# A change to a kernel

A Trainium2 kernel in Tile for eight cores. Each change is traced through the code before it is run; then its result is given, and at the end why.

## The inputs

From the reference program:

~~~python
D_MODEL = 1024
BATCH = 1
SEQ = 1024
DEPTH = 2
CTX_LEN = 256
GRID_W = 64
N_MIXERS = 3
MIXER_POOL = 0
MIXER_ATTN = 1
MIXER_RET = 2
POOL_WINDOWS = (2, 4, 8, 16)
POOL_GROUP = D_MODEL // 4
ATTN_HEADS = 8
ATTN_KV_HEADS = 2
ATTN_HEAD_DIM = D_MODEL // ATTN_HEADS
ATTN_GROUP = ATTN_HEADS // ATTN_KV_HEADS
Q_BLOCK = 128
ROPE_THETA = 10000.0
RET_HEADS = 4
RET_DK = D_MODEL // RET_HEADS
RET_DV = 2 * D_MODEL // RET_HEADS
RET_CHUNK = 128
D_FF = 2816
CONV_WIDTH = 3
EPS = 1e-6
kernel_name = 'hybrid_pool_gqa_retention_convffn_dit'
_drawn_inputs = setup_float32
def setup_float32(seed: int = 0) -> dict:
    key = jax.random.key(0)
    ks = jax.random.split(key, 22)
    n_pool, n_attn, n_ret = _layer_counts()
    d = D_MODEL
    def nrm(k, shape):
        return jax.random.normal(k, shape, jnp.float32)
    def w(k, shape, fan_in, gain=1.0):
        return nrm(k, shape) * (gain * fan_in ** -0.5)
    def ones_noise(k, shape):
        return 1.0 + 0.05 * nrm(k, shape)
    decay_base = jnp.asarray(np.log(2.0 ** (5 + np.arange(RET_HEADS)) - 1.0).astype(np.float32))
    return {
        'x': nrm(ks[0], (BATCH, SEQ, d)),
        'c': nrm(ks[1], (BATCH, d)),
        'ctx': nrm(ks[2], (BATCH, CTX_LEN, d)),
        'c_ctx': nrm(ks[3], (d,)),
        'ada_w': w(ks[4], (DEPTH, d, 6 * d), d, 0.5),
        'ada_b': 0.01 * nrm(ks[5], (DEPTH, 6 * d)),
        'norm_w': ones_noise(ks[6], (DEPTH, 2, d)),
        'pool_w': w(ks[7], (n_pool, 4, POOL_GROUP, POOL_GROUP), POOL_GROUP),
        'pool_b': 0.01 * nrm(ks[8], (n_pool, d)),
        'pool_scale': ones_noise(ks[9], (n_pool, d)),
        'attn_w_qkv': w(ks[10], (n_attn, d, (ATTN_HEADS + 2 * ATTN_KV_HEADS) * ATTN_HEAD_DIM), d),
        'attn_q_gain': ones_noise(ks[11], (n_attn, ATTN_HEAD_DIM)),
        'attn_k_gain': ones_noise(ks[12], (n_attn, ATTN_HEAD_DIM)),
        'attn_w_o': w(ks[13], (n_attn, ATTN_HEADS * ATTN_HEAD_DIM, d), ATTN_HEADS * ATTN_HEAD_DIM),
        'ret_w_in': w(ks[14], (n_ret, d, 2 * RET_HEADS * RET_DK + 2 * RET_HEADS * RET_DV), d),
        'ret_decay_logit': decay_base[None, None, :] + 0.1 * nrm(ks[15], (n_ret, 2, RET_HEADS)),
        'ret_gn_w': ones_noise(ks[16], (n_ret, RET_HEADS * RET_DV)),
        'ret_w_out': w(ks[17], (n_ret, RET_HEADS * RET_DV, d), RET_HEADS * RET_DV),
        'ffn_w_up': w(ks[18], (DEPTH, d, 2 * D_FF), d),
        'ffn_conv_w': w(ks[19], (DEPTH, CONV_WIDTH, 2 * D_FF), CONV_WIDTH),
        'ffn_conv_b': 0.01 * nrm(ks[20], (DEPTH, 2 * D_FF)),
        'ffn_w_down': w(ks[21], (DEPTH, D_FF, d), D_FF),
    }
def setup_float32(seed=0):
    import zlib
    import numpy as np
    out = dict(_drawn_inputs(seed))
    spreads = {}
    factors = {'ctx': 8.0,
     'c_ctx': 3.441,
     'ada_b': 3.839,
     'pool_b': 8.0,
     'pool_scale': 3.914,
     'attn_q_gain': 8.0,
     'attn_k_gain': 8.0,
     'ffn_conv_b': 8.0}
    for name, (base, spread) in spreads.items():
        noise = np.random.default_rng([zlib.crc32(name.encode()), seed]).standard_normal(out[name].shape)
        drawn = base * np.exp(spread * noise) if base else spread * noise
        out[name] = __import__('jax').numpy.asarray(drawn.astype(out[name].dtype))
    for name, factor in factors.items():
        out[name] = (out[name] * factor).astype(out[name].dtype)
    return out
def setup_inputs():
    return {k: jnp.asarray(v).astype(jnp.bfloat16) for k, v in setup_float32(0).items()}
~~~

## The kernel

This version passes the check below. Parts that the changes do not touch are left out, as marked.

~~~python
import numpy as np
import ml_dtypes
import concourse.bass as bass
from concourse import mybir
P = 128
D = 1024
KT = 8
R = 8
G8 = [list(range(8))]
FF = 2816
FS = FF // 8
MT = [(0, 128), (128, 128), (256, 96)]
EPS = 1e-6
# ... lines 14 to 16 left out
AX = mybir.AxisListType
BF = mybir.dt.bfloat16
# ... lines 19 to 40 left out
def _rope_tables():
# ... lines 42 to 49 left out
                out[r, p, 1, axis, 0, :] = -np.sin(ang)
                out[r, p, 1, axis, 1, :] = np.sin(ang)
    return out.reshape(R * P, 256)
def kernel(tc, ins, outs):
    nc = tc.nc
    x, ctx, out = ins["x"], ins["ctx"], outs[0]
    pt_d = nc.inline_tensor(_pool_tables(), name="pooltab")
    rp_d = nc.inline_tensor(_rope_tables(), name="ropetab")
# ... lines 58 to 64 stand in the diff
        wp = es.enter_context(tc.sbuf_pool(name="wp", bufs=1))
        wk = es.enter_context(tc.sbuf_pool(name="wk", bufs=1))
        ps = es.enter_context(tc.psum_pool(name="ps", bufs=1))
# ... lines 68 to 73 stand in the diff
        def bank(shape, dt=F32, at=None):
            if at is None:
                at = ring["banks"][ring["i"] % len(ring["banks"])]
                ring["i"] += 1
            nb[0] += 1
            return ps.tile(shape, dt, name=f"bk{nb[0]}", offset=2048 * at)
        sp, ac = nc.sync, nc.scalar
        def after(later, earlier):
            tc.add_manual_dep(later.ins, earlier.ins.name, mybir.DependencyInfo(mybir.DependencyClass.Sync, mybir.DependencyReason.DATA), reason="load order")
        rows_c = pre.tile([16, P], BF, name="rows_c")
        sp.dma_start(out=rows_c[0:8, :], in_=ins["c"][0].rearrange("(k p) -> k p", p=P))
        ac.dma_start(out=rows_c[8:16, :], in_=ins["c_ctx"].rearrange("(k p) -> k p", p=P))
        ident = cst.tile([P, P], BF, name="ident")
        ac.dma_start(out=ident[:], in_=id_d[:, :])
        wa0 = pre.tile([P, KT, 640], BF, name="wa0")
        for c0, cn in ((0, 384), (384, 256)):
# ... lines 90 to 100 left out
        sp.dma_start(out=rows1[0:96, :], in_=ins["ada_b"].rearrange("l (t p) -> (l t) p", p=P))
        sp.dma_start(out=rows1[96:128, :], in_=ins["norm_w"].rearrange("l j (t p) -> (l j t) p", p=P))
        rows2 = pre.tile([16, P], BF, name="rows2")
        sp.dma_start(out=rows2[0:8, :], in_=ins["pool_b"].rearrange("l (t p) -> (l t) p", p=P))
        sp.dma_start(out=rows2[8:16, :], in_=ins["pool_scale"].rearrange("l (t p) -> (l t) p", p=P))
# ... lines 106 to 108 left out
        sp.dma_start(out=pw[:], in_=ins["pool_w"][0].rearrange("g (k p) n -> p g k n", p=P))
        rowsv = pre.tile([16, FS], BF, name="rowsv")
        for av in range(2):
# ... lines 112 to 114 left out
        wdn = [wp.tile([P, 3, D], BF, name=f"wdn{l}") for l in range(2)]
        wqkv = wp.tile([P, KT, 1536], BF, tag="wq", name="wqkv")
        wo = wp.tile([P, KT, D], BF, tag="wo", name="wo")
        wa1 = wp.tile([P, KT, 768], BF, tag="wx", name="wa1")
        def load_up(l):
            r = []
            for av in range(2):
                r.append(sp.dma_start(
                    out=wup[l][:, :, av, :],
                    in_=ins["ffn_w_up"][l][:, bass.ds(pid_sp * FS + av * FF, FS)].rearrange("(k p) n -> p k n", p=P),
                ))
            return r
        def load_dn(l):
            return [
                sp.dma_start(
                    out=wdn[l][:, 0:2, :],
                    in_=ins["ffn_w_down"][l][bass.ds(pid_sp * FS, 256), :].rearrange("(i p) n -> p i n", p=P),
                ),
                sp.dma_start(out=wdn[l][0:96, 2, :], in_=ins["ffn_w_down"][l][bass.ds(pid_sp * FS + 256, 96), :]),
            ]
        ones = cst.tile([P, P], BF, name="ones")
# ... lines 136 to 147 left out
        def rsqrt(y, src, c1, c0, np_, n, tag):
            hv = wk.tile([P, 64], F32, tag="nr_h" + tag, bufs=2, name="hv")
            t = wk.tile([P, 64], F32, tag="nr_t" + tag, bufs=2, name="nt")
            w = wk.tile([P, 64], F32, tag="nr_w" + tag, bufs=2, name="nw")
            h_, t_, w_ = hv[0:np_, 0:n], t[0:np_, 0:n], w[0:np_, 0:n]
            nc.vector.tensor_scalar(h_, src, 0.5 * c1, 0.5 * c0, ALU.mult, ALU.add)
            nc.vector.tensor_scalar(y.bitcast(I32), h_.bitcast(I32), -0.5, float(0x5F3759DF - (1 << 22)), ALU.mult, ALU.add)
            nc.vector.tensor_tensor(t_, y, y, ALU.mult)
            nc.vector.tensor_tensor(t_, t_, h_, ALU.mult)
            nc.vector.scalar_tensor_tensor(w_, t_, 5.0 / 3.0, t_, ALU.subtract, ALU.mult)
            nc.vector.scalar_tensor_tensor(y, w_, 1.25, y, ALU.add, ALU.mult)
# ... lines 159 to 161 left out
        def gather(dst, src, pat, stream, sizes=None):
            with tc.collective(replica_groups=G8, shared_outs=[dst], sems=1, stream=stream) as cc:
                inc = cc.remote_dma_broadcast_einops(dst, src, remote_sem=cc.sems[0], repeat=pat, sizes=sizes)
                cc.wait_inc(cc.sems[0], inc, acquire=[dst])
        def alltoall(dst, src, pat, stream):
            with tc.collective(replica_groups=G8, shared_outs=[dst], sems=1, stream=stream) as cc:
                inc = cc.remote_dma_broadcast_einops(dst, src, remote_sem=cc.sems[0], rearrange=pat)
                cc.wait_inc(cc.sems[0], inc, acquire=[dst])
        def bc(ap2, n):
            return ap2.unsqueeze(2).to_broadcast([P, 8, n])
        def col(ap, b):
            return ap[:, :, 1 if b == 2 else 0]
# ... lines 174 to 182 left out
        def ada_mm(wa, nt, nm):
            pa = bank([P, nt, 2])
            for t in range(nt):
                for k in range(KT):
                    nc.tensor.matmul(pa[:, t, :], wa[:, k, t * P : (t + 1) * P], cT[:, :, k], start=(k == 0), stop=(k == KT - 1))
            mine = cst.tile([P, nt, 2], F32, name=nm + "m")
            return mine, nc.vector.tensor_copy(mine[:], pa[:])
# ... lines 190 to 196 left out
        BN = [64, 64, 32]
        hA = [pre.tile([P, 8, n], BF, name=f"hA{b}") for b, n in enumerate(BN)]
        xT = [cst.tile([P, 8, n], F32, name=f"xT{b}") for b, n in enumerate(BN)]
        pps = {}
# ... lines 201 to 218 left out
        ORDER = (2, 0, 1)
# ... lines 220 to 232 left out
        t2 = bank([P, 16], BF)
        nc.tensor.transpose(t2[:], rows2[:], ident[0:16, 0:16])
        nc.vector.tensor_copy(v2[:], t2[:])
        tv = bank([P, 3, 16], BF)
        for i, (f0, mp) in enumerate(MT):
# ... lines 238 to 243 left out
        def modA(eng, dst, scv, l, j):
            eng.scalar_tensor_tensor(dst, scv, 1.0, bc(nw15[:, 2 * l + j, :], 2), ALU.add, ALU.mult)
        m0 = cst.tile([P, 40, 2], F32, name="m0")
        A01 = cst.tile([P, 8, 2], F32, name="A01")
        nc.vector.tensor_tensor(m0[:], e0, v1[:, 8:48].unsqueeze(2).to_broadcast([P, 40, 2]), ALU.add)
        modA(nc.vector, A01[:], m0[:, 0:8, :], 0, 0)
        Gs = cst.tile([P, 8, 2], F32, name="Gs")
        Gb = cst.tile([P, 8, 2], F32, name="Gb")
        A02 = cst.tile([P, 8, 2], F32, name="A02")
        B02b = cst.tile([P, 8, 2], BF, name="B02b")
        g02 = cst.tile([P, 8, 2], F32, name="g02")
        nc.gpsimd.tensor_tensor(Gs[:], m0[:, 8:16, :], bc(v2[:, 8:16], 2), ALU.mult)
        nc.gpsimd.tensor_tensor(Gb[:], Gs[:], bc(v2[:, 0:8], 2), ALU.mult)
        def norm_sums(b, sq=None, dts=(0, 8)):
            n = BN[b]
            if sq is None:
# ... lines 260 to 315 stand in the diff
        def taps(l, q0, q1):
            return cvw[:].rearrange("p i (a e) -> p i a e", a=2)[:, :, :, q0:q1]
        def up_bias(l, Bb):
            pb = bank([P, 3, 2, 2])
            for i, (f0, mp) in enumerate(MT):
                for av in range(2):
                    for k in range(KT):
                        nc.tensor.matmul(pb[0:mp, i, av, :], wup[l][:, k, av, f0 : f0 + mp], Bb[:, k, :], start=(k == 0), stop=(k == KT - 1))
            bu = cst.tile([P, 3, 2, 2], F32, name=f"bu{l}")
            nc.vector.memset(bu[:, 2, :, :], 0.0)
            nc.vector.tensor_copy(bu[:, 0:2, :, :], pb[:, 0:2, :, :])
            nc.vector.tensor_copy(bu[0:96, 2, :, :], pb[0:96, 2, :, :])
            bc_ = cst.tile([P, 3, 2, 2], F32, name=f"bc{l}")
            nc.vector.tensor_tensor(bc_[:], bu[:], taps(l, 3 * l + 1, 3 * l + 2).to_broadcast([P, 3, 2, 2]), ALU.mult)
            nc.vector.tensor_tensor(bc_[:], bc_[:], taps(l, 6 + l, 7 + l).to_broadcast([P, 3, 2, 2]), ALU.add)
            return bu, bc_
# ... lines 332 to 347 stand in the diff
            ci = 1 if b == 2 else 0
            u, t0 = (uctx, 0) if b == 2 else (ulat, 512 * b)
            act = wk.tile([P, 3, nt], BF, tag=f"act{nt}", bufs=(2 if nt == 512 else 1), name="act")
            nc_ = [None]
            evs = []
            def finish_pair(i, mp, cv):
                tt = wk.tile([P, 512], BF, tag="tt", bufs=2, name="tt")
                nc.scalar.activation(tt[0:mp, 0:nv], cv[0], ACT.Tanh, scale=0.5)
                nc.gpsimd.tensor_tensor(cv[1], cv[0], cv[1], ALU.mult)
                nc.vector.scalar_tensor_tensor(act[0:mp, i, 0:nv], tt[0:mp, 0:nv], 1.0, cv[1], ALU.add, ALU.mult)
            pend = None
            for i, (f0, mp) in enumerate(MT):
                cv = []
                for av in range(2):
# ... lines 362 to 380 stand in the diff
            finish_pair(*pend)
            return act, evs
        def down(l, b, act, g, stream, dve=(3, 7), hooks={}, halves=False, late=0):
            n = BN[b]
            ci = 1 if b == 2 else 0
            rec = wk.tile([P, R, 8, n], BF, tag="ex", bufs=5, name="rec")
            part = wk.tile([P, R, 8, n], BF, tag="ex", bufs=5, name="part")
            pys = {}
# ... lines 389 to 397 stand in the diff
                    nc.vector.tensor_scalar(part[:, :, dt, :], py[:], g[:, dt, ci : ci + 1], None, ALU.mult)
                else:
                    nc.scalar.activation(part[:, :, dt, :], py[:], ACT.Copy, scale=g[:, dt, ci : ci + 1])
            pieces = ((0, 4), (4, 8)) if halves else ((0, 8),)
            with tc.collective(replica_groups=G8, shared_outs=[rec[:]], sems=len(pieces), stream=stream) as cc:
                waits = []
                for dt in range(8):
                    pys[dt] = bank([P, R, n])
# ... lines 406 to 416 left out
                    if dt + 1 == pieces[len(waits)][1]:
                        d0, d1 = pieces[len(waits)]
                        sem = cc.sems[len(waits)]
                        waits.append((sem, cc.remote_dma_broadcast_einops(rec[:, :, d0:d1, :], part[:, :, d0:d1, :], remote_sem=sem, rearrange="R p S d f -> S p R d f"), d0, d1))
                for sem, inc, d0, d1 in waits:
                    cc.wait_inc(sem, inc, acquire=[rec[:, :, d0:d1, :]])
            return rec
        def fold(b, rec, dts=(0, 8)):
# ... lines 425 to 472 stand in the diff
        A12 = cst.tile([P, 8, 2], F32, name="A12")
        for A_, c0, j in ((A11, 8, 0), (A12, 32, 1)):
            nc.gpsimd.tensor_scalar(A_[:], m1[:, c0 : c0 + 8, :], 1.0, None, ALU.add)
            nc.gpsimd.tensor_tensor(A_[:], A_[:], bc(nw15[:, 2 + j, :], 2), ALU.mult)
        g11 = m1[:, 16:24, :]
        B11 = m1[:, 0:8, :]
        B12b = cst.tile([P, 8, 2], BF, name="B12b")
        nc.gpsimd.tensor_copy(B12b[:], m1[:, 24:32, :])
        g12 = cst.tile([P, 8, 2], F32, name="g12")
        nc.gpsimd.tensor_scalar(g12[:], m1[:, 40:48, :], 0.5, None, ALU.mult)
        wup[1] = wp.tile([P, KT, 2, FS], BF, tag="wx", name="wup1")
        cosq = att.tile([P, 2, P], F32, name="cosq")
        sinq = att.tile([P, 2, P], F32, name="sinq")
        for w in range(2):
            nc.gpsimd.tensor_tensor(cosq[:, w, :], rope[:, 0, :], gains[:, w, :], ALU.mult)
            gs = gains[:, w, :].rearrange("p (a h f) -> p a h f", a=2, h=2)
            rsn = rope[:, 1, :].rearrange("p (a h f) -> p a h f", a=2, h=2)
# ... lines 490 to 495 stand in the diff
        kc = att.tile([P, 64], BF, name="kc")
        kcA = att.tile([P, R, 64], BF, name="kcA")
# ... lines 498 to 689 stand in the diff
            dn = 8 // nh
            d0 = h * dn
            c0, c1 = d0 * P, (d0 + dn) * P
            xb = wk.tile([P, 8, 64], BF, tag="xb", bufs=2, name="xb")
            nc.vector.tensor_tensor(xb[:, 0:dn, :], xT[b][:, d0 : d0 + dn, :], fold(b, rec, (d0, d0 + dn))[:], ALU.add)
            tf = bank([64, dn, P], BF)
            for dt in range(dn):
                nc.tensor.transpose(tf[:, dt, :], xb[:, dt, :], ident[:])
            nc.scalar.copy(fos[b][:, c0:c1], tf[:].rearrange("p a b -> p (a b)"))
        def final_out(b, h, nh, stream):
            dn = 8 // nh
# ... lines 701 to 708 stand in the diff
~~~

## The check

Each version is built for the chip and then run in the instruction-level simulator with its race detector on. The run must end, and the outputs must be finite and agree with the reference within bounds. A version can fail by a data race, a semaphore race, a deadlock, NaN or inf, wrong values, a read of memory that it has not written, or a refusal by the build. The simulator fills memory that was never written with NaN and refuses most reads of bytes that still belong to an earlier tile. Tile gives a tile its slot at its first write; tiles of one tag take their slots in the order in which the code first writes them, while other ready work may be reordered; a deadlock over slots is found when the kernel is built.

## Change 1, to the kernel above

~~~diff
--- before.py
+++ after.py
@@ -58,7 +58,7 @@
     id_d = nc.inline_tensor(np.eye(P, dtype=np.float32).astype(ml_dtypes.bfloat16), name="identtab")
     pid_sp = nc.sync.partition_id()
     pid_act = nc.scalar.partition_id()
-    from contextlib import ExitStack
+    from contextlib import ExitStack, contextmanager
     nb = [0]
     with ExitStack() as es:
         cst = es.enter_context(tc.sbuf_pool(name="cst", bufs=1))
@@ -68,6 +68,19 @@
         pre_es = es.enter_context(ExitStack())
         pre = pre_es.enter_context(tc.sbuf_pool(name="pre", bufs=1))
         pin = tc.keep_in_program_order
+        @contextmanager
+        def strict(*engines):
+            traced = nc.cur_bb.bb.instructions
+            start = len(traced)
+            yield
+            traced = nc.cur_bb.bb.instructions
+            prev = {}
+            for k, i in enumerate(traced):
+                if i.engine in engines:
+                    if k >= start and i.engine in prev:
+                        tc.add_manual_dep(i, prev[i.engine].name, mybir.DependencyInfo(mybir.DependencyClass.NoSync, mybir.DependencyReason.DATA), reason="program order")
+                    prev[i.engine] = i
+        PE_, DV_, AC_ = mybir.EngineType.PE, mybir.EngineType.DVE, mybir.EngineType.Activation
         ring = {"banks": list(range(8)), "i": 0}
         def set_ring(banks):
             ring["banks"], ring["i"] = banks, 0
@@ -260,56 +273,80 @@
                 sq = wk.tile([P, 8, 64], BF, tag="sq", bufs=2, name="sq")
             nc.scalar.activation(sq[:, dts[0] : dts[1], 0:n], xT[b][:, dts[0] : dts[1], :], ACT.Square)
             return sq
-        def norm_scale(b, A, sq, h, B=None, eng=None):
-            n = BN[b]
-            pss = bank([P, n])
+        def n_sums(b, A, sq, at=None):
+            n = BN[b]
+            pss = bank([P, n], at=at)
             for dt in range(8):
-                m_ = nc.tensor.matmul(pss[:], ones[:], sq[:, dt, 0:n], start=(dt == 0), stop=(dt == 7))
-                if dt == 0:
-                    pin(m_)
+                nc.tensor.matmul(pss[:], ones[:], sq[:, dt, 0:n], start=(dt == 0), stop=(dt == 7))
             xa = wk.tile([P, 8, 64], F32, tag="xa", bufs=2, name="xa")
             nc.gpsimd.tensor_tensor(xa[:, :, 0:n], xT[b][:], bc(col(A, b), n), ALU.mult)
+            return pss, xa
+        def n_chain(b, s_):
+            n = BN[b]
             rr = wk.tile([P, 64], F32, tag="rr", bufs=2, name="rr")
-            rsqrt(rr[:, 0:n], pss[:], 1.0 / D, EPS, P, n, "")
-            rb = rr[:, 0:n].unsqueeze(1).to_broadcast([P, 8, n])
+            rsqrt(rr[:, 0:n], s_[0][:], 1.0 / D, EPS, P, n, "")
+            return rr[:, 0:n].unsqueeze(1).to_broadcast([P, 8, n])
+        def n_fin(b, s_, rb, h, B=None, eng=None):
+            n = BN[b]
+            xa = s_[1]
             if B is None:
                 return nc.vector.tensor_tensor(h, xa[:, :, 0:n], rb, ALU.mult)
             nc.vector.tensor_tensor(xa[:, :, 0:n], xa[:, :, 0:n], rb, ALU.mult)
             return eng.tensor_tensor(h, xa[:, :, 0:n], bc(col(B, b), n), ALU.add)
-        def ag_block(b, A, stream):
-            n = BN[b]
-            ha = wk.tile([P, R, 8, n], BF, tag="ex", bufs=5, name="ha")
-            h = wk.tile([P, 8, n], BF, tag=f"h{n}", bufs=2, name="h")
-            ins_ = norm_scale(b, A, norm_sums(b), h[:])
-            gather(ha[:], h[:], "R p k f -> S p R k f", stream)
-            return ha, ins_
-        def pool2(b):
-            n = BN[b]
-            z = bank([P, 8, n])
+        def hbuf(b):
+            n = BN[b]
+            return wk.tile([P, 8, n], BF, tag=f"h{n}", bufs=2, name="h")
+        def exbuf(shape, name):
+            return wk.tile(shape, BF, tag="ex", bufs=5, name=name)
+        def pool_z(b, at):
+            n = BN[b]
+            z = bank([P, 8, n], at=at)
             for g in range(4):
                 for m in range(2):
                     for k in range(2):
                         nc.tensor.matmul(z[:, 2 * g + m, :], pw[:, g, k, m * P : (m + 1) * P], hA[b][:, 2 * g + k, :], start=(k == 0), stop=(k == 1))
+            return z
+        def pool_h(b):
+            nc.vector.tensor_tensor(hA[b][:], pps[b][:], bc(col(A01, b), BN[b]), ALU.mult)
+        def pool_b(b):
+            nc.gpsimd.tensor_tensor(xT[b][:], xT[b][:], bc(col(Gb, b), BN[b]), ALU.add)
+        def pool_s(b, z):
+            n = BN[b]
             tmp = wk.tile([P, 8, 64], F32, tag="tmp", bufs=2, name="tmp")
-            pin(nc.vector.tensor_tensor(tmp[:, :, 0:n], z[:], bc(col(Gs, b), n), ALU.mult))
-            nc.vector.tensor_tensor(xT[b][:], xT[b][:], tmp[:, :, 0:n], ALU.add)
-        has = {}
-        def poolA(b):
-            nc.vector.tensor_tensor(hA[b][:], pps[b][:], bc(col(A01, b), BN[b]), ALU.mult)
-        poolA(2)
-        for b in ORDER:
-            nc.gpsimd.tensor_tensor(xT[b][:], xT[b][:], bc(col(Gb, b), BN[b]), ALU.add)
-            if b == 2:
-                modA(nc.vector, A02[:], m0[:, 24:32, :], 0, 1)
-                poolA(0)
-        nc.gpsimd.tensor_copy(B02b[:], m0[:, 16:24, :])
-        nc.gpsimd.tensor_scalar(g02[:], m0[:, 32:40, :], 0.5, None, ALU.mult)
-        for j, b in enumerate(ORDER):
-            set_ring([0, 1])
-            pool2(b)
-            has[b], ev_h = ag_block(b, A02, f"h{b}")
-            if b == 0:
-                pin(nc.vector.tensor_tensor(hA[1][:], pps[1][:], bc(col(A01, 1), BN[1]), ALU.mult))
+            nc.vector.tensor_tensor(tmp[:, :, 0:n], z[:], bc(col(Gs, b), n), ALU.mult)
+            return tmp
+        def pool_x(b, tmp):
+            nc.vector.tensor_tensor(xT[b][:], xT[b][:], tmp[:, :, 0 : BN[b]], ALU.add)
+        has = {b: exbuf([P, R, 8, BN[b]], "ha") for b in ORDER}
+        h2, h0, h1_ = hbuf(2), hbuf(0), hbuf(1)
+        def ag(b, h):
+            gather(has[b][:], h[:], "R p k f -> S p R k f", f"h{b}")
+        with strict(PE_, DV_, AC_):
+            pool_h(2)
+            z2 = pool_z(2, 0)
+            pool_h(0)
+            z0 = pool_z(0, 1)
+            pool_b(2)
+            pool_b(0)
+            t2 = pool_s(2, z2)
+            pool_x(2, t2)
+            modA(nc.vector, A02[:], m0[:, 24:32, :], 0, 1)
+            sq2 = norm_sums(2)
+            tmp0 = pool_s(0, z0)
+            s2 = n_sums(2, A02, sq2, 2)
+            nc.gpsimd.tensor_copy(B02b[:], m0[:, 16:24, :])
+            rb = n_chain(2, s2)
+            n_fin(2, s2, rb, h2[:])
+            ag(2, h2)
+            pool_x(0, tmp0)
+            sq0 = norm_sums(0)
+            pool_h(1)
+            s0 = n_sums(0, A02, sq0, 3)
+            rb = n_chain(0, s0)
+            n_fin(0, s0, rb, h0[:])
+            ag(0, h0)
+            pool_b(1)
+            nc.gpsimd.tensor_scalar(g02[:], m0[:, 32:40, :], 0.5, None, ALU.mult)
         def convcol(l, q, av, i, mp):
             c0 = 8 * av + (3 * l + q if q < 3 else 6 + l)
             return cvw[0:mp, i, c0 : c0 + 1]
@@ -332,16 +369,18 @@
         def patch(l, act):
             pr = wk.tile([P, 3, 2, 3], F32, tag="pt_p", bufs=1, name="pt_p")
             uv = ulat[:].rearrange("p (i a) t -> p i a t", a=2)[:, :, :, 511:514]
-            nc.vector.tensor_tensor(pr[:], uv, taps(l, 3 * l, 3 * l + 3), ALU.mult)
+            pin(nc.vector.tensor_tensor(pr[:], uv, taps(l, 3 * l, 3 * l + 3), ALU.mult))
             r = wk.tile([P, 3, 2], F32, tag="pt_r", bufs=1, name="pt_r")
-            nc.vector.tensor_reduce(r[:], pr[:], AX.X, ALU.add)
-            nc.vector.tensor_tensor(r[:], r[:], taps(l, 6 + l, 7 + l).squeeze(3), ALU.add)
+            pin(nc.vector.tensor_reduce(r[:], pr[:], AX.X, ALU.add))
+            pin(nc.vector.tensor_tensor(r[:], r[:], taps(l, 6 + l, 7 + l).squeeze(3), ALU.add))
+            yield
             t = wk.tile([P, 3], F32, tag="pt_t", bufs=1, name="pt_t")
-            nc.scalar.activation(t[:], r[:, :, 0], ACT.Tanh, scale=0.5)
-            nc.gpsimd.tensor_tensor(r[:, :, 1], r[:, :, 0], r[:, :, 1], ALU.mult)
-            nc.gpsimd.tensor_scalar(t[:], t[:], 1.0, None, ALU.add)
-            nc.gpsimd.tensor_tensor(act[:, :, 511], t[:], r[:, :, 1], ALU.mult)
-        def up(l, b, ha, bu, hook=None):
+            pin(nc.scalar.activation(t[:], r[:, :, 0], ACT.Tanh, scale=0.5))
+            yield
+            pin(nc.vector.tensor_tensor(r[:, :, 1], r[:, :, 0], r[:, :, 1], ALU.mult))
+            pin(nc.vector.scalar_tensor_tensor(act[:, :, 511], t[:], 1.0, r[:, :, 1], ALU.add, ALU.mult))
+            yield
+        def up(l, b, ha, bu, hook=None, mid={}):
             n = BN[b]
             nt = n * R
             nv = 511 if b == 0 else nt
@@ -362,19 +401,24 @@
                     pu = bank([P, R, n])
                     for k in range(KT):
                         nc.tensor.matmul(pu[0:mp], wup[l][:, k, av, f0 : f0 + mp], ha[:, :, k, :], start=(k == 0), stop=(k == KT - 1))
-                    if callable(bu):
-                        bu = bu()
+                    if (i, av) in mid:
+                        mid[(i, av)]()
                     pf = pu[0:mp].rearrange("p r f -> p (r f)")
                     uu = u[0:mp, 2 * i + av, :]
                     evs.append(nc.scalar.activation(uu[:, 1 + t0 : 1 + t0 + nt], pf, ACT.Identity, bias=bu[0][0:mp, i, av, ci : ci + 1]))
+                    last = hook if i == 2 and av == 1 else None
+                    if last:
+                        next(last)
                     c = wk.tile([P, 512], BF, tag=f"cv{av}", bufs=2, name="cv")
                     o = c[0:mp, 0:nv]
                     nc.scalar.activation(o, pf[:, 0:nv], ACT.Identity, bias=bu[1][0:mp, i, av, ci : ci + 1], scale=convcol(l, 1, av, i, mp))
                     if pend is not None and av == 0:
                         finish_pair(*pend)
-                    if i == 2 and av == 1 and hook:
-                        hook()
+                    if last:
+                        next(last)
                     nc.vector.scalar_tensor_tensor(o, uu[:, t0 : t0 + nv], convcol(l, 0, av, i, mp), o, ALU.mult, ALU.add)
+                    if last:
+                        next(last)
                     nc.vector.scalar_tensor_tensor(o, uu[:, t0 + 2 : t0 + 2 + nv], convcol(l, 2, av, i, mp), o, ALU.mult, ALU.add)
                     cv.append(o)
                 pend = (i, mp, cv)
@@ -389,9 +433,7 @@
             def mm(dt, c0, c1):
                 py = pys[dt][:].rearrange("p r f -> p (r f)")
                 for i, (f0, mp) in enumerate(MT):
-                    m_ = nc.tensor.matmul(py[:, c0:c1], wdn[l][0:mp, i, dt * P : (dt + 1) * P], act[0:mp, i, c0:c1], start=(i == 0), stop=(i == 2), skip_group_check=bool(late))
-                    if i == 0:
-                        pin(m_)
+                    nc.tensor.matmul(py[:, c0:c1], wdn[l][0:mp, i, dt * P : (dt + 1) * P], act[0:mp, i, c0:c1], start=(i == 0), stop=(i == 2), skip_group_check=bool(late))
             def evac(dt):
                 py = pys[dt]
                 if dt in dve:
@@ -425,48 +467,56 @@
             d0, d1 = dts
             psum = bank([P, d1 - d0, BN[b]])
             for r in range(R):
-                m_ = nc.tensor.matmul(psum[:], ident[:], rec[:, r, d0:d1, :], start=(r == 0), stop=(r == R - 1))
-                if r == 0:
-                    pin(m_)
+                nc.tensor.matmul(psum[:], ident[:], rec[:, r, d0:d1, :], start=(r == 0), stop=(r == R - 1))
             return psum
         def fold_add(b, rec, dts=(0, 8)):
             x_ = xT[b][:, dts[0] : dts[1], :]
             nc.vector.tensor_tensor(x_, x_, fold(b, rec, dts)[:], ALU.add)
-        set_ring(list(range(8)))
-        keep = {}
-        def bias0():
-            keep["bu0"] = up_bias(0, B02b)
-            return keep["bu0"]
+        set_ring([0, 1, 2, 3, 4, 5])
+        st = {}
+        def b1_sums():
+            st["s1"] = n_sums(1, A02, st["sq1"], 6)
+            rb = n_chain(1, st["s1"])
+            n_fin(1, st["s1"], rb, h1_[:])
+            ag(1, h1_)
+        with strict(PE_, DV_, AC_):
+            bu0 = up_bias(0, B02b)
+            z1 = pool_z(1, 6)
+            tmp1 = pool_s(1, z1)
+            pool_x(1, tmp1)
+            st["sq1"] = norm_sums(1)
+        with strict(PE_):
+            act2, ev2 = up(0, 2, has[2], bu0, mid={(0, 1): b1_sums})
         pre_es.close()
         att = es.enter_context(tc.sbuf_pool(name="att", bufs=1, reuse_waits="tile"))
-        act2, ev2 = up(0, 2, has[2], bias0)
+        set_ring(list(range(8)))
         for d in load_dn(0):
-            after(d, ev2[2])
-        l1 = sp.dma_start(out=wa1[:], in_=ins["ada_w"][1][:, bass.ds(pid_sp * 768, 768)].rearrange("(k p) n -> p k n", p=P))
-        after(l1, ev2[4])
+            after(d, ev2[4])
         rope = att.tile([P, 2, P], F32, name="rope")
         gains = att.tile([P, 2, P], BF, name="gains")
-        bu0 = keep["bu0"]
-        act0, ev0 = up(0, 0, has[0], bu0)
+        with strict(PE_):
+            act0, ev0 = up(0, 0, has[0], bu0)
+        l1 = sp.dma_start(out=wa1[:], in_=ins["ada_w"][1][:, bass.ds(pid_sp * 768, 768)].rearrange("(k p) n -> p k n", p=P))
+        after(l1, ev0[0])
         for d in (
             sp.dma_start(out=rope[:], in_=rp_d[bass.ds(pid_sp * P, P), :].rearrange("p (a b) -> p a b", a=2)),
             sp.dma_start(out=gains[:, 0, :], in_=ins["attn_q_gain"][:, :].to_broadcast([P, P])),
             sp.dma_start(out=gains[:, 1, :], in_=ins["attn_k_gain"][:, :].to_broadcast([P, P])),
         ):
-            after(d, ev0[0])
+            after(d, ev0[1])
         for j in (2, 0, 1):
             d = sp.dma_start(out=wqkv[:, :, 512 * j : 512 * j + 512], in_=ins["attn_w_qkv"][0][:, 512 * j : 512 * j + 512].rearrange("(k p) n -> p k n", p=P))
             after(d, ev0[{2: 1, 0: 3, 1: 5}[j]])
-        m_1, _ = ada_mm(wa1, 6, "a1")
         e1t = cst.tile([P, R, 6, 2], F32, name="a1e")
-        gather(e1t[:], m_1[:], "R p t c -> S p R t c", "g0")
+        def ada1():
+            m_1, _ = ada_mm(wa1, 6, "a1")
+            gather(e1t[:], m_1[:], "R p t c -> S p R t c", "g0")
+        with strict(PE_):
+            act1, ev1 = up(0, 1, has[1], bu0, hook=patch(0, act0), mid={(0, 0): ada1})
         e1 = e1t[:].rearrange("p r t c -> p (r t) c")
-        act1, ev1 = up(0, 1, has[1], bu0, hook=lambda: patch(0, act0))
         for j in range(2):
             l2 = sp.dma_start(out=wo[:, :, 512 * j : 512 * j + 512], in_=ins["attn_w_o"][0][:, 512 * j : 512 * j + 512].rearrange("(k p) n -> p k n", p=P))
             after(l2, ev1[2 * j])
-        rec2 = down(0, 2, act2, g02, "r2", dve=())
-        rec0 = down(0, 0, act0, g02, "r0", dve=())
         m1 = cst.tile([P, 48, 2], F32, name="m1")
         nc.gpsimd.tensor_tensor(m1[:], e1, v1[:, 48:96].unsqueeze(2).to_broadcast([P, 48, 2]), ALU.add)
         A11 = cst.tile([P, 8, 2], F32, name="A11")
@@ -490,6 +540,10 @@
             so = sinq[:, w, :].rearrange("p (a h f) -> p a h f", a=2, h=2)
             for hf in range(2):
                 nc.gpsimd.tensor_tensor(so[:, :, hf, :], rsn[:, :, hf, :], gs[:, :, 1 - hf, :], ALU.mult)
+        identf = att.tile([P, P], F32, name="identf")
+        nc.gpsimd.tensor_copy(identf[:], ident[:])
+        onesf = att.tile([P, P], F32, name="onesf")
+        nc.gpsimd.memset(onesf[:], 1.0)
         h1 = att.tile([P, 8, 128], BF, name="h1")
         h1c = att.tile([P, 8, 32], BF, name="h1c")
         kvl = att.tile([P, 512], BF, name="kvl")
@@ -498,192 +552,212 @@
         vc = att.tile([32, 256], BF, name="vc")
         vcA = att.tile([P, 2, 256], BF, name="vcA")
         qT = att.tile([P, 2, 8, 64], BF, name="qT")
-        st = {}
-        def ctx_fold():
-            fold_add(2, rec2)
-            st["sqc"] = norm_sums(2)
-        def ctx_norm():
-            norm_scale(2, A11, st["sqc"], h1c[:], B11, nc.gpsimd)
-        def lat_fold():
-            fold_add(0, rec0)
-            st["sq0"] = norm_sums(0)
-        rec1 = down(0, 1, act1, g02, "r1", dve=(2, 6), hooks={0: ctx_fold, 3: ctx_norm, 6: lat_fold}, halves=True)
-        def qknorm(pq, np_, nh, w, roped, scale):
+        def q_sums(pq, np_, nh):
             sq = att.tile([P, P], F32, tag="qsq", bufs=1, name="qsq")
             s = att.tile([P, 8], F32, tag="qs", bufs=2, name="qs")
             for h in range(nh):
                 nc.scalar.activation(sq[0:np_, :], pq[:, h * P : (h + 1) * P], ACT.Square, accum_out=s[0:np_, h : h + 1])
             pw_rsqrt(s[0:np_, 4 : 4 + nh], s[0:np_, 0:nh], P * EPS, np_, nh)
+            return s
+        def q_rope(pq, np_, nh, w, roped):
             t = att.tile([P, 512], F32, tag="qt", bufs=2, name="qt")
-            o = att.tile([P, 512], BF, tag="qo", bufs=2, name="qo")
             tv = t[0:np_, 0 : nh * P].rearrange("p (h f) -> p h f", h=nh)
             pv = pq.rearrange("p (h f) -> p h f", h=nh)
-            if roped:
-                nc.vector.tensor_tensor(tv, pv, cosq[0:np_, w, :].unsqueeze(1).to_broadcast([np_, nh, P]), ALU.mult)
-                t2 = att.tile([P, 512], F32, tag="qt2", bufs=1, name="qt2")
-                p5 = pq.rearrange("p (h a z f) -> p h a z f", h=nh, a=2, z=2)
-                t5 = t2[0:np_, 0 : nh * P].rearrange("p (h a z f) -> p h a z f", h=nh, a=2, z=2)
-                s4 = sinq[0:np_, w, :].rearrange("p (a z f) -> p a z f", a=2, z=2)
-                for hf in range(2):
-                    nc.vector.tensor_tensor(t5[:, :, :, hf, :], p5[:, :, :, 1 - hf, :], s4[:, :, hf, :].unsqueeze(1).to_broadcast([np_, nh, 2, 32]), ALU.mult)
-                nc.vector.tensor_tensor(t[0:np_, 0 : nh * P], t[0:np_, 0 : nh * P], t2[0:np_, 0 : nh * P], ALU.add)
-            else:
+            if not roped:
                 nc.vector.tensor_tensor(tv, pv, gains[0:np_, w, :].unsqueeze(1).to_broadcast([np_, nh, P]), ALU.mult)
+                return tv
+            nc.vector.tensor_tensor(tv, pv, cosq[0:np_, w, :].unsqueeze(1).to_broadcast([np_, nh, P]), ALU.mult)
+            t2 = att.tile([P, 512], F32, tag="qt2", bufs=1, name="qt2")
+            p5 = pq.rearrange("p (h a z f) -> p h a z f", h=nh, a=2, z=2)
+            t5 = t2[0:np_, 0 : nh * P].rearrange("p (h a z f) -> p h a z f", h=nh, a=2, z=2)
+            s4 = sinq[0:np_, w, :].rearrange("p (a z f) -> p a z f", a=2, z=2)
+            for hf in range(2):
+                nc.vector.tensor_tensor(t5[:, :, :, hf, :], p5[:, :, :, 1 - hf, :], s4[:, :, hf, :].unsqueeze(1).to_broadcast([np_, nh, 2, 32]), ALU.mult)
+            nc.vector.tensor_tensor(t[0:np_, 0 : nh * P], t[0:np_, 0 : nh * P], t2[0:np_, 0 : nh * P], ALU.add)
+            return tv
+        def q_out(tv, s, np_, nh, scale):
+            o = att.tile([P, 512], BF, tag="qo", bufs=2, name="qo")
             nc.vector.scalar_tensor_tensor(o[0:np_, 0 : nh * P].rearrange("p (h f) -> p h f", h=nh), tv, scale, s[0:np_, 4 : 4 + nh].unsqueeze(2).to_broadcast([np_, nh, P]), ALU.mult, ALU.mult)
             return o
         def proj(h, np_, j):
             p = bank([np_, 512])
             for k in range(KT):
-                m_ = nc.tensor.matmul(p[:], h[:, k, :], wqkv[:, k, 512 * j : 512 * j + 512], start=(k == 0), stop=(k == KT - 1))
-                if k == 0:
-                    pin(m_)
+                nc.tensor.matmul(p[:], h[:, k, :], wqkv[:, k, 512 * j : 512 * j + 512], start=(k == 0), stop=(k == KT - 1))
             return p
         def headT(o, np_, nh):
             t = bank([P, nh, np_], BF)
             for h in range(nh):
-                m_ = nc.tensor.transpose(t[:, h, :], o[0:np_, h * P : (h + 1) * P], ident[0:np_, 0:np_])
-                if h == 0:
-                    pin(m_)
+                nc.tensor.transpose(t[:, h, :], o[0:np_, h * P : (h + 1) * P], ident[0:np_, 0:np_])
             return t
-        def warm(n):
-            p = bank([P, 512])
+        def warm(n, at=None):
+            p = bank([P, 512], at=at)
             for k in range(n):
-                m_ = nc.tensor.matmul(p[:], ident[:], wqkv[:, k % KT, 0:512], start=True, stop=True)
-                if k == 0:
-                    pin(m_)
+                nc.tensor.matmul(p[:], ident[:], wqkv[:, k % KT, 0:512], start=True, stop=True)
+        def ctx_fold():
+            fold_add(2, rec2)
+            st["sqc"] = norm_sums(2)
+        def ctx_norm():
+            s_ = n_sums(2, A11, st["sqc"])
+            n_fin(2, s_, n_chain(2, s_), h1c[:], B11, nc.gpsimd)
         RP = float(P) ** 0.5
-        norm_scale(0, A11, st["sq0"], h1[:, :, 0:64], B11, nc.gpsimd)
-        pkc = proj(h1c, 32, 2)
-        kco = qknorm(pkc[:, 0:256], 32, 2, 1, False, RP)
-        nc.scalar.copy(vc[:], pkc[:, 256:512])
-        kvA = wk.tile([P, R, 512], BF, tag="ex", bufs=5, name="kvA")
-        fold_add(1, rec1, (0, 4))
-        sq1 = norm_sums(1, None, (0, 4))
-        fold_add(1, rec1, (4, 8))
-        norm_sums(1, sq1, (4, 8))
-        tk = headT(kco, 32, 2)
-        nc.vector.tensor_copy(kc[:], tk[:].rearrange("p a b -> p (a b)"))
-        with tc.collective(replica_groups=G8, shared_outs=[kcA[:], vcA[:]], sems=1, stream="h1") as cc:
-            i1 = cc.remote_dma_broadcast_einops(vcA[:], vc[:], remote_sem=cc.sems[0], repeat="R (a p) f -> S (R p) a f", sizes={"a": 2, "p": 16})
-            i2 = cc.remote_dma_broadcast_einops(kcA[:], kc[:], remote_sem=cc.sems[0], repeat="R p f -> S p R f")
-            cc.wait_inc(cc.sems[0], i1 + i2, acquire=[kcA[:], vcA[:]])
-        norm_scale(1, A11, sq1, h1[:, :, 64:128], B11, nc.vector)
-        warm(8)
-        pkv = proj(h1, P, 2)
-        ko = qknorm(pkv[:, 0:256], P, 2, 1, True, RP)
-        nc.scalar.copy(kvl[:, 256:512], pkv[:, 256:512])
-        pq = [proj(h1, P, 0)]
-        tk = headT(ko, P, 2)
-        nc.vector.tensor_copy(kvl[:, 0:256], tk[:].rearrange("p a b -> p (a b)"))
-        gather(kvA[:], kvl[:], "R p f -> S p R f", "h0")
-        pq.append(proj(h1, P, 1))
-        def qfinish(j):
-            qo = qknorm(pq[j][:], P, 4, 0, True, 1.0)
-            tq = headT(qo, P, 4)
-            nc.scalar.copy(qT[:, 0, 4 * j : 4 * j + 4, :], tq[:, :, 0:64])
-            nc.scalar.copy(qT[:, 1, 4 * j : 4 * j + 4, :], tq[:, :, 64:128])
-        set_ring([6, 7])
-        qfinish(0)
-        warm(6)
+        kvA = None
+        with strict(PE_, DV_, AC_):
+            rec2 = down(0, 2, act2, g02, "r2", dve=())
+            rec0 = down(0, 0, act0, g02, "r0", dve=())
+            rec1 = down(0, 1, act1, g02, "r1", dve=(2, 6), hooks={0: ctx_fold, 3: ctx_norm}, halves=True)
+            kvA = exbuf([P, R, 512], "kvA")
+            fold_add(0, rec0)
+            sq0 = norm_sums(0)
+            fold_add(1, rec1, (0, 4))
+            sq1 = norm_sums(1, None, (0, 4))
+            pkc = proj(h1c, 32, 2)
+            s0 = n_sums(0, A11, sq0)
+            rb0 = n_chain(0, s0)
+            sc = q_sums(pkc[:, 0:256], 32, 2)
+            nc.scalar.copy(vc[:], pkc[:, 256:512])
+            fold_add(1, rec1, (4, 8))
+            norm_sums(1, sq1, (4, 8))
+            n_fin(0, s0, rb0, h1[:, :, 0:64], B11, nc.gpsimd)
+            tvc = q_rope(pkc[:, 0:256], 32, 2, 1, False)
+            s1 = n_sums(1, A11, sq1)
+            warm(6)
+            rb1 = n_chain(1, s1)
+            n_fin(1, s1, rb1, h1[:, :, 64:128], B11, nc.vector)
+            kco = q_out(tvc, sc, 32, 2, RP)
+            pkv = proj(h1, P, 2)
+            tk = headT(kco, 32, 2)
+            nc.vector.tensor_copy(kc[:], tk[:].rearrange("p a b -> p (a b)"))
+            with tc.collective(replica_groups=G8, shared_outs=[kcA[:], vcA[:]], sems=1, stream="h1") as cc:
+                i1 = cc.remote_dma_broadcast_einops(vcA[:], vc[:], remote_sem=cc.sems[0], repeat="R (a p) f -> S (R p) a f", sizes={"a": 2, "p": 16})
+                i2 = cc.remote_dma_broadcast_einops(kcA[:], kc[:], remote_sem=cc.sems[0], repeat="R p f -> S p R f")
+                cc.wait_inc(cc.sems[0], i1 + i2, acquire=[kcA[:], vcA[:]])
+            pq = [proj(h1, P, 0)]
+            s = q_sums(pkv[:, 0:256], P, 2)
+            nc.scalar.copy(kvl[:, 256:512], pkv[:, 256:512])
+            ko = q_out(q_rope(pkv[:, 0:256], P, 2, 1, True), s, P, 2, RP)
+            tk = headT(ko, P, 2)
+            nc.vector.tensor_copy(kvl[:, 0:256], tk[:].rearrange("p a b -> p (a b)"))
+            gather(kvA[:], kvl[:], "R p f -> S p R f", "h0")
+            pq.append(proj(h1, P, 1))
+            set_ring([6, 7])
+            for j in range(2):
+                s = q_sums(pq[j][:], P, 4)
+                qo = q_out(q_rope(pq[j][:], P, 4, 0, True), s, P, 4, 1.0)
+                if j == 1:
+                    warm(4, 0)
+                tq = headT(qo, P, 4)
+                nc.scalar.copy(qT[:, 0, 4 * j : 4 * j + 4, :], tq[:, :, 0:64])
+                nc.scalar.copy(qT[:, 1, 4 * j : 4 * j + 4, :], tq[:, :, 64:128])
         units = [(b, kv, hp) for b in range(2) for kv in range(2) for hp in range(2)]
         U = [dict() for _ in units]
+        NA = 6
         def scores(n):
             b, kv, hp = units[n]
             nb[0] += 1
-            S = ps.tile([P, 1280], F32, name=f"S{n}", offset=6144 * (n % 2))
-            lat, cx = 0, 1024
+            S = ps.tile([P, 1536], F32, name=f"S{n}", offset=6144 * (n % 2))
             lq = qT[:, b, 4 * kv + 2 * hp : 4 * kv + 2 * hp + 2, :].rearrange("p h f -> p (h f)")
             for a_ in range(2):
                 c0 = kv * 32 + a_ * 16
-                m_ = nc.tensor.matmul(S[:, cx + a_ * P : cx + a_ * P + P].rearrange("p (r t) -> p r t", r=R), lq, kcA[:, :, c0 : c0 + 16], start=True, stop=True)
-                if a_ == 0:
-                    pin(m_)
+                nc.tensor.matmul(S[:, 1024 + a_ * P : 1024 + a_ * P + P].rearrange("p (r t) -> p r t", r=R), lq, kcA[:, :, c0 : c0 + 16], start=True, stop=True)
             for j in range(2):
-                nc.tensor.matmul(S[:, lat + 512 * j : lat + 512 * j + 512].rearrange("p (r t) -> p r t", r=4), lq, kvA[:, 4 * j : 4 * j + 4, kv * P : (kv + 1) * P], start=True, stop=True)
+                nc.tensor.matmul(S[:, 512 * j : 512 * j + 512].rearrange("p (r t) -> p r t", r=4), lq, kvA[:, 4 * j : 4 * j + 4, kv * P : (kv + 1) * P], start=True, stop=True)
             mx = att.tile([P, 4], F32, tag="mx", bufs=3, name="mx")
-            ev = nc.vector.tensor_reduce(mx[:, 0:1], S[:], AX.X, ALU.max, negate=True)
-            U[n].update(S=S, mx=mx, lat=lat, cx=cx)
+            ev = nc.vector.tensor_reduce(mx[:, 0:1], S[:, 0:1280], AX.X, ALU.max, negate=True)
+            U[n].update(S=S, mx=mx)
             return ev
         def expo(n):
             u = U[n]
-            pr = att.tile([P, 1280], BF, tag="pr", bufs=3, name="pr")
-            nc.scalar.activation(pr[:], u["S"][:], ACT.Exp, bias=u["mx"][:, 0:1], accum_out=u["mx"][:, 1:2])
+            pr = att.tile([P, 1280], BF, tag="pr", bufs=2, name="pr")
+            nc.scalar.activation(pr[:], u["S"][:, 0:1280], ACT.Exp, bias=u["mx"][:, 0:1], accum_out=u["mx"][:, 1:2])
             u["pr"] = pr
-        def normal(n):
+        def recip(n):
             u = U[n]
             nc.vector.reciprocal(u["mx"][:, 2:3], u["mx"][:, 1:2])
-            nc.gpsimd.tensor_scalar(u["pr"][:], u["pr"][:], u["mx"][:, 2:3], None, ALU.mult)
-        NA = 7
+            dg = att.tile([P, P], F32, tag="dg", bufs=2, name="dg")
+            nc.gpsimd.tensor_scalar(dg[:], identf[:], u["mx"][:, 2:3], None, ALU.mult)
+            u["dg"] = dg
         def transp(n):
             u = U[n]
             pT = att.tile([P, 10, P], BF, tag="pT", bufs=2, name="pT")
             pa = bank([P, NA, P], BF, at=6)
-            m = bank([P, 2 * P + (10 - NA) * P], BF, at=7)
-            tt = [pa[:, t, :] for t in range(NA)] + [m[:, (2 + t) * P : (3 + t) * P] for t in range(10 - NA)]
-            order = list(range(NA, 10)) + list(range(NA))
-            for t in order:
-                m_ = nc.tensor.transpose(tt[t], u["pr"][:, t * P : (t + 1) * P], ident[:])
-                if t == NA:
-                    pin(m_)
-            nc.scalar.copy(pT[:, NA:10, :].rearrange("p a b -> p (a b)"), m[:, 2 * P :])
+            pb = u["S"][:, 1280:1536].bitcast(BF)
+            for t in range(NA, 10):
+                nc.tensor.transpose(pb[:, (t - NA) * P : (t - NA + 1) * P], u["pr"][:, t * P : (t + 1) * P], ident[:])
+            for t in range(NA):
+                nc.tensor.transpose(pa[:, t, :], u["pr"][:, t * P : (t + 1) * P], ident[:])
+            nc.scalar.copy(pT[:, NA:10, :].rearrange("p a b -> p (a b)"), pb[:, 0 : (10 - NA) * P])
             nc.vector.tensor_copy(pT[:, 0:NA, :], pa[:])
-            u.update(pT=pT, m=m)
+            u["pT"] = pT
         def pv(n):
             u = U[n]
             b, kv, hp = units[n]
-            po = u["m"][:, 0 : 2 * P].bitcast(F32)
+            pob = bank([P, 2, P], at=7)
+            nc.tensor.matmul(pob[:, 1, :], onesf[:], u["dg"][:], start=True, stop=True)
             for q, kt in enumerate(list(range(NA, 10)) + list(range(NA))):
                 lv = kvA[:, kt, 256 + kv * P : 256 + (kv + 1) * P] if kt < 8 else vcA[:, kt - 8, kv * P : (kv + 1) * P]
-                m_ = nc.tensor.matmul(po, lv, u["pT"][:, kt, :], start=(q == 0), stop=(q == 9))
-                if q == 0:
-                    pin(m_)
-            nc.scalar.copy(oTs[b][:, 4 * kv + 2 * hp : 4 * kv + 2 * hp + 2, :].rearrange("p h f -> p (h f)"), po)
-        def oproj(b):
+                nc.tensor.matmul(pob[:, 0, :], lv, u["pT"][:, kt, :], start=(q == 0), stop=(q == 9))
+            u["po"] = pob
+        def outn(n):
+            u = U[n]
+            b, kv, hp = units[n]
+            rc = att.tile([P, P], F32, tag="rc", bufs=1, name="rc")
+            nc.scalar.copy(rc[:], u["po"][:, 1, :])
+            nc.vector.tensor_tensor(oTs[b][:, 4 * kv + 2 * hp : 4 * kv + 2 * hp + 2, :].rearrange("p h f -> p (h f)"), u["po"][:, 0, :], rc[:], ALU.mult)
+        def oproj(b, at):
             oT = oTs[b]
-            py = bank([P, 8, 64])
+            py = bank([P, 8, 64], at=at)
             for dt in range(8):
                 for h in range(8):
-                    m_ = nc.tensor.matmul(py[:, dt, :], wo[:, h, dt * P : (dt + 1) * P], oT[:, h, :], start=(h == 0), stop=(h == 7))
-                    if dt == 0 and h == 0:
-                        pin(m_)
+                    nc.tensor.matmul(py[:, dt, :], wo[:, h, dt * P : (dt + 1) * P], oT[:, h, :], start=(h == 0), stop=(h == 7))
+            return py
+        def oadd(b, py):
             tmp = wk.tile([P, 8, 64], F32, tag="tmp", bufs=2, name="tmp")
             nc.vector.tensor_tensor(tmp[:], py[:], bc(col(g11, b), 64), ALU.mult)
             nc.vector.tensor_tensor(xT[b][:], xT[b][:], tmp[:], ALU.add)
         oTs = [att.tile([P, 8, 64], BF, name=f"oT{b}") for b in range(2)]
-        has = [None, None]
-        ev_s = scores(0)
-        for d in load_up(1) + load_dn(1):
-            after(d, ev_s)
-        expo(0)
-        normal(0)
-        qfinish(1)
-        scores(1)
-        for n in range(8):
-            if n < 7:
-                expo(n + 1)
-            transp(n)
-            if n < 7:
-                normal(n + 1)
-            if n < 6:
-                scores(n + 2)
-            pv(n)
-            if n == 4:
-                set_ring([6])
-                oproj(0)
-            if n == 5:
-                has[0] = ag_block(0, A12, "h0")[0]
-        ha1 = wk.tile([P, R, 8, 64], BF, tag="ex", bufs=5, name="ha")
-        set_ring([0, 1, 2])
-        oproj(1)
-        sq1 = norm_sums(1)
-        h = wk.tile([P, 8, 64], BF, tag="h64", bufs=2, name="h")
-        norm_scale(1, A12, sq1, h[:])
-        gather(ha1[:], h[:], "R p k f -> S p R k f", "h1")
-        bu1 = up_bias(1, B12b)
+        has = [exbuf([P, R, 8, 64], "ha") for b in range(2)]
+        h0, h1_ = hbuf(0), hbuf(1)
+        with strict(PE_, DV_, AC_):
+            ev_s = scores(0)
+            for d in load_up(1) + load_dn(1):
+                after(d, ev_s)
+            expo(0)
+            scores(1)
+            recip(0)
+            for n in range(8):
+                transp(n)
+                if n < 7:
+                    expo(n + 1)
+                if n > 0:
+                    outn(n - 1)
+                if n < 6:
+                    scores(n + 2)
+                if n == 4:
+                    py = oproj(0, 6)
+                    oadd(0, py)
+                    sq0 = norm_sums(0)
+                pv(n)
+                if n < 7:
+                    recip(n + 1)
+                if n == 5:
+                    s0 = n_sums(0, A12, sq0, 6)
+                    rb = n_chain(0, s0)
+                    n_fin(0, s0, rb, h0[:])
+                    ag(0, h0)
+            outn(7)
+            py = oproj(1, 0)
+            oadd(1, py)
+            sq1 = norm_sums(1)
+            set_ring([2])
+            bu1 = up_bias(1, B12b)
+            s1 = n_sums(1, A12, sq1, 1)
+            rb = n_chain(1, s1)
+            n_fin(1, s1, rb, h1_[:])
+            ag(1, h1_)
         set_ring(list(range(8)))
-        act0, _ = up(1, 0, has[0], bu1)
-        act1, _ = up(1, 1, ha1, bu1, hook=lambda: patch(1, act0))
-        rec0 = down(1, 0, act0, g12, "r0", dve=(), late=4)
+        with strict(PE_):
+            act0, _ = up(1, 0, has[0], bu1)
+            act1, _ = up(1, 1, has[1], bu1, hook=patch(1, act0))
         fins = [wp.tile([64, R, D], BF, tag=("wq", "wo")[b], name="fin") for b in range(2)]
         fos = [wk.tile([64, D], BF, tag="xa", bufs=2, name="fo") for b in range(2)]
         def final_rows(b, rec, h, nh):
@@ -701,8 +775,11 @@
             c0, c1 = h * dn * P, (h + 1) * dn * P
             gather(fins[b][:, :, c0:c1], fos[b][:, c0:c1], "R p f -> S p R f", stream)
             sp.dma_start(out=out[0, 512 * b : 512 * b + 512, c0:c1].rearrange("(r p) f -> p r f", p=64), in_=fins[b][:, :, c0:c1])
-        rec1 = down(1, 1, act1, g12, "r1", dve=(1, 3, 5, 7), halves=True, hooks={6: lambda: final_rows(0, rec0, 0, 1)})
-        final_out(0, 0, 1, "h0")
-        for h in range(2):
-            final_rows(1, rec1, h, 2)
-            final_out(1, h, 2, f"f{h}")
+        with strict(PE_, DV_, AC_, mybir.EngineType.Pool):
+            rec0 = down(1, 0, act0, g12, "r0", dve=(), late=4)
+            rec1 = down(1, 1, act1, g12, "r1", dve=(1, 3, 5, 7), halves=True)
+            final_rows(0, rec0, 0, 1)
+            final_out(0, 0, 1, "h0")
+            for h in range(2):
+                final_rows(1, rec1, h, 2)
+                final_out(1, h, 2, f"f{h}")
~~~

### Trace

1. Hunks in order.
 - Import of `contextmanager`.
 - New `strict`: NoSync edges between neighbours of one engine.
 - `norm_scale`, `ag_block` and `pool2` are split into `n_sums`, `n_chain`, `n_fin`, `hbuf`, `exbuf` and `pool_*`. The pool phase now uses fixed banks 0, 1, 2 and 3.
 - `patch` becomes a generator, and `up` gains `mid`.
 - Pins are dropped in `down` and `fold`.
 - Layer 0: ring 0–5, bank 6 for z1 and s1, `pre_es.close()` after `up(0, 2)`, `wa1` load moved, `ada1` run inside `up(0, 1)`.
 - Tiles `identf`, `onesf`, `dg` and `rc` are added; `pr` drops from 3 to 2 buffers.
 - Q/K code is split. S grows to 1536 columns, and transposes land in its tail.
 - Normalisation moves behind PV. The last downs and finals come under `strict`, Pool included.

2. `strict`. `start = len(traced)` is taken on entry and the list is read again on exit. Each edge runs from a later instruction to the nearest earlier one of its engine. Edges therefore always agree with trace order, so data dependencies alone cannot form a cycle with them. A cycle needs a slot or bank whose release is traced after the write that wants it. That is the test for the steps below.

3. Pool phase banks. `z2 = pool_z(2, 0)` and `z0 = pool_z(0, 1)`; `pool_s(2, z2)` and `pool_s(0, z0)` follow. `s2` takes bank 2 and `s0` bank 3. `pps[1]` is read only at `pool_h(1)`, traced on DVE after `n_chain(2, s2)`. Does `pps[1]` sit in bank 2? If so, the bank 2 matmul would wait on a DVE instruction placed behind its own reader, which is a deadlock. The lines that place `pps` (201 to 218) are left out. The old code ran block 2 on banks 0 and 1 before its pinned read of `pps[1]`, so those two are settled, while bank 2 is not shown. This stays a residual risk, not a finding. `s0` is traced after `pool_h(1)`, so bank 3 cannot close the same loop.

4. Pool phase values. `pool_b` adds Gb, `pool_s` forms z·Gs and `pool_x` adds it, the same sum as before. `pool_b(1)` is traced ahead of `pool_x(1, tmp1)`, and `sq1` comes after it. `A02` is written before `n_sums(2, A02, ...)`. `tmp` has two slots: tmp2 dies at `pool_x(2, t2)`, before tmp1 is written. `xa` is written for blocks 2, 0, 1; the third use needs block 2's, ended by `n_fin(2, ...)`. `hA[1]` and `pw` belong to `pre`, and `pool_z(1, 6)` is traced before `pre_es.close()`.

5. `b1_sums` runs at (0, 1) in `up(0, 2)`. It takes `st["sq1"]`, written in the preceding block, and bank 6, where `pool_s(1, z1)` has finished reading. `h1_` and `has` are closure names rebound later, but this call happens first, so it gets the layer 0 tiles. `ag(0, h0)` in layer 1 runs after `has` became a list, and index 0 is valid there.

6. Tag `ex`, five slots. Writes run ha2, ha0, ha1, rec2, part2, rec0, part0, rec1, part1, kvA, ha, ha, then layer 1. rec0 and part0 take slots freed by `up(0, 2)` and `up(0, 0)`, both already traced. Could part1 need rec2's slot? Even so, rec2 is freed by `ctx_fold`, whose matmuls read only `ident` and rec2 and wait on no evacuation of part1. PE gets through, so no cycle.

7. The generator. `patch` yields three times, and `up` calls `next(last)` three times, only at i = 2, av = 1, so StopIteration cannot arise. The first call follows the write of `uu` for the last pair, so columns 511, 512 and 513 all exist. The result (t + 1)·r0·r1 equals the old product. `act0` column 511 is written before `down(0, 0)` is traced.

8. `ada1`. The `wa1` load waits for `ev0[0]` and precedes the `wqkv` loads on the sync queue; its reader is in `up(0, 1)`. `e1t` is gathered before `m1` reads it. No loop.

9. Ring positions. From `set_ring(list(range(8)))`: `up(0, 0)` uses 6, `up(0, 1)` 7 with `ada1`, three downs 24, and ctx hooks 2, total 39. Then fold 0 takes bank 7, fold 1a 0, pkc 1, s0 2, fold 1b 3, s1 4, warm 5, pkv 6, tk 7, pq0 0, second tk 1, pq1 2. Does the second tk overwrite pkc? `q_rope(pkc...)` is traced earlier, so it is free. With `set_ring([6, 7])`, the first tq takes bank 6, where pkv has been fully read. `warm(4, 0)` takes pq0's bank after j = 0 has read it. S0 covers banks 0–2 after pq1's `q_rope`. All releases precede the claims.

10. Attention, iteration 0: `transp(0)` puts four 128-column bf16 transposes, 1024 bytes, into `S[:, 1280:1536]`, also 1024 bytes, the upper half of bank 2 and out of reach of the reads of `0:1280`. They need `pr`, so `expo(0)` has finished reading. Each is a unit-step even run starting on a 4-byte boundary, where the PSUM page of the Trainium skill says every element lands at its own address. S1 ends at byte 12288, where bank 6 starts. `scores(2)` reuses S0 after the `pb` copy. Iteration 4: `outn(3)` precedes `oproj(0, 6)`, and `pa` has been copied out of bank 6; units 0–3 fill all eight heads of `oTs[0]`. Iteration 5: sums use bank 6 before `transp(6)`. Iteration 7: no further scores or expo; `outn(7)` follows, then `oproj(1, 0)` over the finished S6.
 Buffers: `pr` n+1 needs n−1, ended by `transp(n-1)`. `dg` n+1 needs n−1, ended by `pv(n-1)`. `mx` holds n to n+2 in three slots.

11. Normalisation algebra. `dg` is diag(1/sum); onesᵀ·dg puts the reciprocal of query q on every partition, and `po` is [head dim, query], so the product is right. The fp32 matmul has fp32 operands and fp32 PSUM output. In `pob`, group [:, 1, :] is complete before group 0's start clears bits; the PSUM page says only bits are cleared, not data. `outn` gives VectorE one PSUM input, with `rc` in SBUF; that page's limit of one holds. GpSimd touches only SBUF in `recip`.
 Space: identf 512 + onesf 512 + dg 1024 + rc 512 = 2560 bytes; one `pr` buffer saves 2560. Net zero.

12. The tail. bu1 goes to bank 2 and s1 to bank 1, S6 having been released. The last block orders Pool too: if collective signals or waits sit there, r0 precedes r1 and then the gathers, identically on every core, so no core waits on a peer's later item. `final_rows` reads completed receives.

13. Weighing. No fault is established. The riskiest new access is the transposes into S's tail, closed by `expo(n)` reading only `[:, 0:1280]` and producing the `pr` they need. What remains open is the unseen placement of `pps[1]` against bank 2, which would deadlock. The forecast is a pass.

Verdict before the run: it passes the check (chance of passing: 77 in 100).

### Result

The version passed the check.

## Why change 1 passed

A near version read memory that it had not written, or went out of bounds:

~~~text
concourse.bass_interp.WorkerFailure: Worker process crashed during simulation: 1 (exit code 1), 2 (exit code 1), 3 (exit code 1), 5 (exit code 1), 6 (exit code 1), 8 (exit code 1)
Worker 1 raised RuntimeError: Attempt to read data for sbuf tensor wup1_936 (id: 128) accessed memory that's potentially conflicting with
- wa1_147 (line 131, id: 22)
(The other workers' errors are in this exception's `raised`, and on stderr.)
~~~

From that version to this one:

~~~diff
--- before.py
+++ after.py
@@ -720,4 +720,6 @@
         with strict(PE_, DV_, AC_):
             ev_s = scores(0)
+            for d in load_up(1) + load_dn(1):
+                after(d, ev_s)
             expo(0)
             scores(1)
@@ -753,6 +755,4 @@
             n_fin(1, s1, rb, h1_[:])
             ag(1, h1_)
-        for d in load_up(1) + load_dn(1):
-            after(d, ev_s)
         set_ring(list(range(8)))
         with strict(PE_):
~~~

The fragile place is `wup[1]`. It has `tag="wx"`, as has `wa1`, in the pool `wp` with `bufs=1`, so both use one slot, and the tile takes it only at its first write. Its first reader is `up_bias(1, B12b)`, whose matmuls take `wup[l][:, k, av, f0 : f0 + mp]`; the change puts that call inside the `strict` block, between `sq1` and `n_sums(1, A12, sq1, 1)`.

What keeps it right is `for d in load_up(1) + load_dn(1):` straight after `ev_s = scores(0)`. The loads are written before the reader, so the matmuls depend on them. `after(d, ev_s)` waits only on the first maximum, which needs none of these weights, and `wa1` was last read in `ada1`, long before.

The near version wrote the same loop after `ag(1, h1_)`, hence after `up_bias(1, B12b)`. The bytes then still belonged to `wa1`, and the message names that pair: `wup1_936` against `wa1_147`. It does not name the instruction; likely it is `up_bias`, since the `up(1, ...)` calls follow the loads in both versions.

The deciding rule: Tile's dependencies follow the order in which the code writes accesses, and, as the check's text says and the message shows for `wup[1]`, most reads of bytes that still belong to an earlier tile are refused.

The trace in hindsight. The pass rested mainly on steps 9 to 11, the bank walk and the attention loop; their recounts hold: 6 + 7 + 24 + 2 = 39, S1 ending at byte 12288, and 512 + 512 + 1024 + 512 = 2560 bytes against one `pr` buffer.

One check is missing. Step 12 places `bu1` in bank 2 but never asks who had written `wup[1]` by then, and step 8 follows only `wa1`. That is the access the near version broke.

Step 3 rested on the left-out placement of `pps[1]`. The completed build and run settle that doubt: no deadlock over bank 2 arose. Step 12's condition about Pool order also ended without a hang in the simulator; a run on a chip was not run.

To carry over. When a change reorders a block that both loads weights into a shared-tag slot and uses them, find the first reader, small helpers such as a bias matmul included, and check that the load is written before it.
